# A change to a kernel

A Trainium2 kernel in raw Bass. Each change is traced through the code before it is run; then its result is given, and at the end why.

## The inputs

From the reference program:

~~~python
D_MODEL = 1024
BATCH = 1
SEQ = 512
DEPTH = 1
DEC_BATCH = 8
DEC_SEQ = 8
PAST_LEN = 4096
PAGE_SIZE = 128
BRANCH_W = 512
CHUNK = 128
GM_GROUPS = 8
GM_HD = BRANCH_W // GM_GROUPS
RW_HEADS = 8
RW_HD = BRANCH_W // RW_HEADS
RW_W_LORA = 64
RW_A_LORA = 64
RW_G_LORA = 128
RW_COLS = 3 * BRANCH_W + RW_W_LORA + RW_A_LORA + RW_G_LORA
XA_HEADS = 4
XA_HD = BRANCH_W // XA_HEADS
N_MEM = 256
N_BRANCH = 3
IN_COLS = 2 * BRANCH_W + RW_COLS + BRANCH_W + N_BRANCH * D_MODEL
IN_SPLITS = (BRANCH_W, 2 * BRANCH_W, 2 * BRANCH_W + RW_COLS, 3 * BRANCH_W + RW_COLS)
RW_SPLITS = (BRANCH_W, 2 * BRANCH_W, 3 * BRANCH_W, 3 * BRANCH_W + RW_W_LORA,
             3 * BRANCH_W + RW_W_LORA + RW_A_LORA)
N_GROUPS = 4
EXP_PER_GROUP = 8
EXP_TOPK = 2
EXP_FF = 512
RMS_EPS = 1e-6
LN_EPS = 1e-5
GN_EPS = 64e-5
kernel_name = "hybrid_gmlp_rwkv7_memxattn_hiermoe_step"
~~~

The reference program's inputs, by name, type and shape:

~~~text
x_prompt: float32 [1, 512, 1024]
x_sample: float32 [8, 8, 1024]
state_rwkv_S: float32 [1, 8, 8, 64, 64]
state_rwkv_shift: float32 [1, 8, 1792]
cache_mem_k: float32 [1, 8, 256, 4, 128]
cache_mem_v: float32 [1, 8, 256, 4, 128]
mem_prompt: float32 [1, 256, 1024]
norm1_g: float32 [1, 1024]
w_in: float32 [1, 1024, 6400]
gate_b: float32 [1, 3072]
gm_ln_g: float32 [1, 512]
gm_ln_b: float32 [1, 512]
gm_ws: float32 [1, 8, 128, 128]
gm_bs: float32 [1, 8, 128]
rw_mu: float32 [1, 1792]
rw_w0: float32 [1, 512]
rw_w2: float32 [1, 64, 512]
rw_a0: float32 [1, 512]
rw_a2: float32 [1, 64, 512]
rw_g2: float32 [1, 128, 512]
rw_k_k: float32 [1, 512]
rw_k_a: float32 [1, 512]
rw_r_k: float32 [1, 8, 64]
rw_lnx_g: float32 [1, 512]
rw_lnx_b: float32 [1, 512]
xa_wk: float32 [1, 1024, 512]
xa_wv: float32 [1, 1024, 512]
w_branch: float32 [1, 3, 512, 1024]
w_out: float32 [1, 1024, 1024]
norm2_g: float32 [1, 1024]
rg_w: float32 [1, 1024, 4]
rg_b: float32 [1, 4]
re_w: float32 [1, 4, 1024, 8]
re_b: float32 [1, 4, 8]
e_wg: float32 [1, 4, 8, 1024, 512]
e_wu: float32 [1, 4, 8, 1024, 512]
e_wd: float32 [1, 4, 8, 512, 1024]
final_g: float32 [1024]
~~~

## The kernel

This version passes the check below. Parts that the changes do not touch are left out, as marked.

~~~python
from contextlib import ExitStack
import concourse.bass as bass
import concourse.mybir as mybir
import numpy as np
from concourse.alu_op_type import AluOpType as ALU
ACT = mybir.ActivationFunctionType
AX = mybir.AxisListType
F32 = mybir.dt.float32
F32R = mybir.dt.float32r
I32 = mybir.dt.int32
U32 = mybir.dt.uint32
D = 1024
KD = D // 128
SEQ = 512
DB, DS = 8, 8
NS = DB * DS
NT = SEQ + NS
W = 512
NB = W // 128
# ... lines 20 to 24 left out
HD = 64
CH = 128
GG = 8
NM = 256
XH = 4
NG, NE = 4, 8
EX = NG * NE
# ... lines 32 to 46 left out
    def __init__(self, sem, names, ahead=0):
        self.sem, self.names, self.at, self.ahead = sem, list(names), {}, ahead
# ... lines 49 to 52 left out
    def done(self, instruction, name):
        assert self.names[self.next % len(self.names)] == name, (self.names[self.next % len(self.names)], name)
        self.next += 1
        instruction.then_inc(self.sem, 1)
    def wait(self, engine, name, i=0):
        value = i * len(self.names) + (self.ahead * len(self.names) + self.at[name])
        if isinstance(i, int):
            engine.wait_ge(self.sem, value)
        else:
            await_round(engine, self.sem, value)
# ... lines 63 to 66 left out
        self.engine, self.sem, self.base, self.n = engine, sem, 0, 0
# ... lines 68 to 80 left out
    def add(kind, src, width, parts, tiles=KD):
# ... lines 82 to 99 left out
def build(nc, x_prompt, x_sample, state_rwkv_S, state_rwkv_shift, cache_mem_k, cache_mem_v, mem_prompt,
# ... lines 101 to 106 left out
    with ctx:
# ... lines 108 to 113 left out
        def sb(name, shape, dtype=F32, at=None):
            n = 4
            for s in shape[1:]:
                n *= s
            return nc.alloc_sbuf_tensor_at(name, shape, dtype, offset=place(n) if at is None else at)
        def sem(name):
            return ctx.enter_context(nc.semaphore(name))
        banks8 = ctx.enter_context(nc.psum_tensor("bank", [128, 8, 512], F32))
        psum = [banks8[:, b, :] for b in range(8)]
# ... lines 123 to 133 left out
        ident = sb("ident", [128, 128])
        i64 = sb("i64", [128, 64])
        ones = sb("ones", [128, 128])
        before = sb("before", [128, 128])
# ... lines 138 to 160 left out
        o_xa = sb("o_xa", [128, NB, NT], F32, z + 18432)
        z3 = z + 27648
# ... lines 163 to 165 left out
        rows = sb("rows", [P_OK, 128], F32, z3 + 28672)
# ... lines 167 to 176 left out
        w2 = sb("w2a2", [128, W], F32, zs + 27904)
        g2 = sb("g2", [128, W], F32, zs + 29952)
# ... lines 179 to 212 left out
        ug = sb("ug", [128, 5, W], F32, z3)
        vg = sb("vg", [128, 5, W], F32, z3 + 10240)
        wn = sb("wn", [128, GG, CH], F32, z3 + 20480)
        wt = sb("wt", [128, GG, CH], F32, z3 + 24576)
        wsn = sb("wsn", [NS, GG, NS], F32, z3 + 28672)
        wst = sb("wst", [NS, GG, NS], F32, z3 + 30720)
        lng = sb("lng", [128, 2, W], F32, z3 + 32768)
# ... lines 220 to 231 stand in the diff
        prob = sb("prob", [128, XH, NM], F32, z3 + 47104)
        prt = sb("prt", [128, XH * 2, 128], F32, z3 + 51200)
        smx = sb("smx", [128, 4, XH], F32, z3 + 55296)
        assert z3 + 55360 <= 229368
# ... lines 236 to 321 left out
        kinds = [u[0] for u in units]
        first_unit = {k: kinds.index(k) for k in kinds}
        x_loaded = [sem(f"xrows{t}_loaded") for t in range(5)]
# ... lines 325 to 331 stand in the diff
        consts_ready = sem("consts_ready")
        Steps.constant = consts_ready
        hi_ready, lo_ready, unit_used = sem("hi_ready"), sem("lo_ready"), sem("unit_used")
# ... lines 335 to 356 left out
        dve_r = Steps(sem("dve_r"), ["prev"] + [("mixed", b) for b in MIX[0:6]] + [("sum", b) for b in range(NB)] + ["floor", "norm"]
                      + [("kkn", 0), ("b0", 0), ("kkn", 1), ("b0", 1), ("mixed", 0), ("kkn", 2), ("b0", 2), ("mixed", 1)]
                      + [("kkn", 3), ("b0", 3), ("mixed", 2), ("mixed", 3)] + [(w, b) for w in ("kf", "rk") for b in range(NB)]
                      + [("done", b) for b in range(NB)] + ["ends", "last"] + [("mixed", b) for b in range(8, 12)])
        pool_r = Steps(sem("pool_r"), [("last", b) for b in MIX])
# ... lines 362 to 383 left out
        dve_st = Steps(sem("dve_st"), ["bw"] + [("spread", b) for b in range(NB)] + [("s", 0)]
                       + [("scale", b) for b in range(NB)] + [("s", c) for c in range(1, NC)])
        pe_gn = Steps(sem("pe_gn"), [("mean", 0), ("bonus", 0), ("var", 0), ("scale", 0), ("g", 0), ("bonus", 1), ("g", 1),
                                     ("mean", 1, 0), ("mean", 1, 1), ("var", 1), ("scale", 1, 0), ("scale", 1, 1)])
# ... lines 388 to 394 left out
        act_g = Steps(sem("act_g"), ["w0", "w1", "ws", "root"] + [("o", t) for t in range(5)])
        dve_g = Steps(sem("dve_g"), ["var"] + [("vn", t) for t in range(5)] + [("o", t) for t in range(5)])
        pool_g = Steps(sem("pool_g"), ["zero", "causal"])
# ... lines 398 to 406 stand in the diff
        act_m = Steps(sem("act_m"), [("oh", n) for n in range(3)] + [("mh", d) for d in range(KD)])
        dve_m = Steps(sem("dve_m"), [("ol", n) for n in range(3)] + [("ml", d) for d in range(KD)])
        w_in_v = w_in[0].rearrange("(k p) n -> p k n", p=128)
# ... lines 410 to 426 left out
        dve_t = Steps(sem("dve_t"), ["sumsq", "ms", "rstd", "lg", "dg", "sel", "places", "rows", "lists", "addr", "de", "c12", "tab"])
        pool_t = Steps(sem("pool_t"), ["far", "rows", "xg"])
# ... lines 429 to 439 left out
        def moe_sp(sp):
# ... lines 441 to 447 left out
            sp.dma_start(fgb[:, :], final_g.rearrange("(a d) -> a d", a=1).to_broadcast([128, D])).then_inc(fg_loaded, 16)
# ... lines 449 to 474 left out
            for t in range(4):
                dve_f.wait(sp, ("y", t))
                sp.dma_start(y_prompt[0, 128 * t:128 * t + 128, :], h[:, t, :]).then_inc(stored, 16)
            dve_f.wait(sp, ("y", 4))
            sp.dma_start(y_sample.rearrange("b t d -> (b t) d"), h[0:NS, 4, :]).then_inc(stored, 16)
            sp.wait_ge(stored, 16 * (6 + NB + 5))
# ... lines 481 to 519 left out
        def out_act(act, c):
# ... lines 521 to 529 left out
            for t, (_, tn) in enumerate(TILES):
# ... lines 531 to 538 left out
                act_o.done(act.activation(sqj[0:tn, :], h[0:tn, t, 256 * c:256 * c + 256], ACT.Square,
                                          accum_out=ssqp[0:tn, c, t:t + 1]), ("sq", c, t))
# ... lines 541 to 581 left out
        def moe_pe(pe):
# ... lines 583 to 591 left out
            dve_t.wait(pe, "rows")
# ... lines 593 to 674 left out
        def moe_dve(dve, seq):
            pool_t.wait(dve, "rows")
# ... lines 677 to 696 left out
            def top(src, n):
                for t in range(5):
                    last = dve.max(mx[n][:, t, :], src[:, t, :])
                seq(last)
                for t in range(5):
                    last = dve.max_index(mi[n][:, t, :], mx[n][:, t, :], src[:, t, :])
# ... lines 703 to 714 left out
            for k in range(2):
                last = dve.scalar_tensor_tensor(eid[:, k, :], ix[:, 0, :], float(NE), ix[:, 1 + k, :], ALU.mult, ALU.add)
            seq(last)
            for k in range(2):
                last = dve.tensor_tensor(oh12[:, k, :, :], iota5(EX), wide(eid[:, k, :], EX), ALU.is_equal)
# ... lines 720 to 791 left out
        def moe_pool(pool, seq):
# ... lines 793 to 798 left out
            for n in range(2):
                for k in range(2):
                    last = pool.iota(row_i[:, n, k, :], [[256 * (n + 1), 5]], base=2 + 2 * n * k, channel_multiplier=2 * (n + 1))
# ... lines 802 to 840 left out
        def general_sp(sp):
            pe_m.wait(sp, ("d", EX - 1))
            with sp.If(some_overflow(sp)):
                with sp.Fori(0, EX) as e:
                    for n in range(3):
                        src = (wgu[n] if n < 2 else wdn)[bass.ds(e, 1)].rearrange("a p k f -> (a p) k f")
                        sp.dma_start(slots[n][:, :].rearrange("p (k n) -> p k n", k=4 if n < 2 else 2), src).then_inc(more_loaded, 16)
# ... lines 848 to 906 left out
        def _(sp):
            def load_unit(u):
# ... lines 909 to 922 left out
                src = {"in": w_in[0], "wk": xa_wk[0], "wv": xa_wv[0], "out": w_out[0]}[what]
# ... lines 924 to 929 left out
            def store(out, in_):
                sp.dma_start(out, in_).then_inc(stored, 16)
            for t in range(4):
                sp.dma_start(x_sb[:, t, :], x_prompt[0, 128 * t:128 * t + 128, :]).then_inc(x_loaded[t], 16)
                if t == 0:
                    sp.dma_start(g1b[:, :], norm1_g.to_broadcast([128, D])).then_inc(g1_loaded, 16)
# ... lines 936 to 941 left out
            for at, src in ((P_MU, rw_mu), (P_W0, rw_w0), (P_A0, rw_a0), (P_KK, rw_k_k), (P_KA, rw_k_a),
                            (P_RK, rw_r_k.rearrange("a h n -> a (h n)")), (P_GB, gate_b), (P_LG, rw_lnx_g), (P_LB, rw_lnx_b),
                            (P_G2, norm2_g)):
                v = src.rearrange("a (c p) -> (a c) p", p=128)
                sp.dma_start(rows[at:at + v.shape[0], :], v).then_inc(par_loaded, 16)
            sp.dma_start(okr[:, :], gm_bs[0]).then_inc(par_loaded, 16)
            load_units(1, 2, 3)
            for b in range(DB):
                sp.dma_start(bs_s[DS * b:DS * b + DS, :], gm_bs[0, :, 0:DS].rearrange("g t -> t g"),
# ... lines 951 to 962 left out
            sp.wait_ge(stored, 16 * (2 + NB))
# ... lines 964 to 967 left out
            sp.wait_ge(stored, 16 * (3 + NB))
            sp.dma_start(wn[:, :, :], gm_ws[0].rearrange("g t s -> t g s")).then_inc(gm_loaded, 16)
            sp.dma_start(lng[:, 0, :], gm_ln_g.to_broadcast([128, W])).then_inc(gm_loaded, 16)
            sp.dma_start(lng[:, 1, :], gm_ln_b.to_broadcast([128, W])).then_inc(gm_loaded, 16)
            pool_g.wait(sp, "zero")
            for b in range(DB):
                sp.dma_start(wsn[DS * b:DS * b + DS, :, DS * b:DS * b + DS],
                             gm_ws[0, :, 0:DS, 0:DS].rearrange("g t s -> t g s")).then_inc(diag_loaded, 16)
# ... lines 976 to 979 left out
            sp.wait_ge(stored, 16 * (4 + NB))
# ... lines 981 to 989 left out
            sp.dma_start(g2b[:, :], norm2_g.to_broadcast([128, D])).then_inc(g2_loaded, 16)
# ... lines 991 to 994 left out
            sp.dma_start(rb[:, 0:NG], rg_b.to_broadcast([128, NG])).then_inc(wr_loaded, 16)
            sp.dma_start(rb[:, NG:NG + EX], re_b.rearrange("a g e -> a (g e)").to_broadcast([128, EX])).then_inc(wr_loaded, 16)
            for n in range(2 * DB):
# ... lines 998 to 1009 stand in the diff
            sp.dma_start(tab_d.rearrange("(p n) a -> p (n a)", p=128), far[:, :]).then_inc(far_stored, 16)
            sp.wait_ge(unit_used, first_unit["out"])
            for t in range(4):
# ... lines 1013 to 1016 left out
        def _(pe):
            def unit(u):
# ... lines 1019 to 1025 left out
                if kind in ("rwkv", "q", "merge"):
                    def rows(tile0, wcols, nk, xh_, xl_, m):
# ... lines 1028 to 1037 left out
                    if kind == "merge":
                        b = (n // 2) % 3
                        rows(0, 0, KD, xn_(xnh), xn_(xnl), 0)
                        mm = rows(KD, 0, NB, lambda k, c: oh[:, NB * b + k, c], lambda k, c: ol[:, NB * b + k, c], 1)
                    else:
                        for m in range(2):
                            mm = rows(0, 128 * m, KD, xn_(xnh), xn_(xnl), m)
# ... lines 1045 to 1172 left out
            def scores(it):
                pair_ = PAIRS[it]
                if it == 0:
                    dve_r.wait(pe, "last")
# ... lines 1177 to 1196 left out
            def level(c, n):
                a, t, last = place_of[c][1], sx[set_of[c]], levels_of[c] - 1
# ... lines 1199 to 1266 left out
            def each_sample(bank, x, terms):
                for b in range(NB):
# ... lines 1269 to 1272 left out
                    for t in range(DB):
                        for p in (0, 64):
                            mm = pe.matmul(psum[bank][p:p + 64, 64 * b + DS * t:64 * b + DS * t + DS], s0t[p:p + 64, b, t, :],
                                           ra[p:p + 64, b, SMP, x, DS * t:DS * t + DS], start=False, stop=(t == DB - 1),
                                           skip_group_check=True)
# ... lines 1278 to 1290 left out
            def sample_s(b, bank):
                n = set_of[SMP]
                dve_st.wait(pe, ("scale", b))
                for lhs, rhs in ((us_t[:, b, :], bsp), (vb[n][:, 0, b, :], ksp)):
                    for p in (0, 64):
                        pe.matmul(psum[bank][p:p + 64, :], lhs[p:p + 64, :], rhs[p:p + 64, b, :, :], start=(rhs is bsp), stop=False,
                                  skip_group_check=True)
# ... lines 1298 to 1464 left out
            for g in range(GG):
                mm = pe.transpose(psum[2][0:NS, NS * g:NS * g + NS], wsn[:, g, :], ident[0:NS, 0:NS])
# ... lines 1467 to 1476 left out
            for t, (t0, tn) in enumerate(TILES):
# ... lines 1478 to 1480 left out
                for b in range(NB):
                    mm = pe.transpose(psum[t % 3][:, 128 * b:128 * b + tn], ug[0:tn, t, 128 * b:128 * b + 128],
                                      ident[0:tn, 0:tn])
# ... lines 1484 to 1489 left out
            for n, (m, g) in enumerate(MG):
                bank = psum[6 + n % 2]
                if n >= 2:
                    dve_x.wait(pe, ("lo", *MG[n - 2]))
                for k in range(4):
                    mm = pe.transpose(bank[:, 128 * k:128 * k + 128], mn[:, m, 512 * g + 128 * k:512 * g + 128 * k + 128],
                                      ident[:, :])
                pe_x.done(mm, ("mem", m, g))
            dve_x.wait(pe, ("lo", 1, 1))
# ... lines 1499 to 1502 left out
            for m in range(2):
                for x in range(XH):
                    mm = pe.transpose(psum[6 + m][:, 128 * x:128 * x + 128], kn[:, m, 128 * x:128 * x + 128], ident[:, :])
                pe_x.done(mm, f"kt{m}")
            act_x.wait(pe, "kt1")
            def score(t, t0, tn):
                for x in range(XH):
                    mm = pe.matmul(psum[x // 2][0:tn, NM * (x % 2):NM * (x % 2) + NM], qt[:, x, t0:t0 + tn], ktm[:, x, :],
                                   start=True, stop=True)
                pe_x.done(mm, ("score", t))
            for t in range(4):
                if t >= 1:
                    act_x.wait(pe, ("p", t - 1))
                    dve_x.wait(pe, ("max", t - 1))
                score(t, 128 * t, 128)
                idle_products(pe, 5, 18)
                dve_x.wait(pe, ("p", t))
                for n in range(8):
                    mm = pe.transpose(psum[2 + n // 4][:, 128 * (n % 4):128 * (n % 4) + 128],
                                      prob[:, n // 2, 128 * (n % 2):128 * (n % 2) + 128], ident[:, :])
                pe_x.done(mm, ("turned", t))
                act_x.wait(pe, ("turned", t))
                dve_x.wait(pe, ("turned", t))
                for x in range(XH):
                    for m in range(2):
                        mm = pe.matmul(psum[4][:, 128 * x:128 * x + 128], vn[:, m, 128 * x:128 * x + 128],
                                       prt[:, 2 * x + m, :], start=(m == 0), stop=(m == 1))
                pe_x.done(mm, ("o", t))
# ... lines 1531 to 1565 stand in the diff
            units_of("merge")
            dve_m.wait(pe, ("ml", KD - 2))
            units_of("out")
            moe_pe(pe)
# ... lines 1570 to 1582 left out
        def unit_low(u):
            _, _, _, c0, c1, tiles = units[u]
            return low[:, u % 4, 0:tiles * (c1 - c0)].rearrange("p (k n) -> p k n", n=c1 - c0)
        def loads_of(u):
# ... lines 1587 to 1592 stand in the diff
        def _(act):
            seq = Sequence(act, act_seq)
            upto = split_plan()
            def split(u):
# ... lines 1597 to 1599 left out
                act.activation(unit_high(u), unit_raw(u), ACT.Copy).then_inc(hi_ready, 1)
            dve_n1.wait(act, "clear")
            act_n1.done(act.activation(rstd[:, 6:7], rstd[:, 7:8], ACT.Sqrt), "table")
            def root(t):
                tn = TILES[t][1]
                act.wait_ge(x_loaded[t], 16)
                act_n1.done(act.activation(xq[0:tn, :], x_sb[0:tn, t, :], ACT.Square, accum_out=ssq[0:tn, t:t + 1]), ("sq", t))
                act_n1.wait(act, ("sq", t))
                act_n1.done(act.activation(rstd[:, t:t + 1], ssq[:, t:t + 1], ACT.Sqrt, bias=rstd[:, 7:8], scale=1.0 / D), ("root", t))
            def high(t):
                t0, tn = TILES[t]
                for g in range(2):
                    pe_n1.wait(act, ("turned", t, g))
                    act_n1.done(act.activation(xnh[:, 4 * g:4 * g + 4, t0:t0 + tn],
                                               psum[(2 * t + g) % 7][:, :].rearrange("p (k n) -> p k n", n=128)[:, :, 0:tn],
                                               ACT.Copy), ("hi", t, g))
# ... lines 1616 to 1625 left out
            act_n1.done(act.activation(par[:, 0:P_OK], psum[7][:, 0:P_OK], ACT.Copy), "par")
            act_n1.done(act.activation(bs_t[:, :], psum[7][:, 128:128 + GG], ACT.Copy), "bs")
            dve_n1.wait(act, "ok")
            def keep(b):
# ... lines 1630 to 1635 left out
                act.activation(mix[n % 2][:, 0:SEQ], pt[:, b, 1:SEQ + 1], ACT.Copy, scale=keep_)
                act_r.done(act.activation(mix[n % 2][:, SEQ:NT].rearrange("p (s t) -> p s t", t=DS), samples(b)[:, :, 1:DS + 1],
                                          ACT.Copy, scale=keep_), ("t", b))
            def decay_or_rate(n):
# ... lines 1640 to 1642 left out
                act.activation(dst[b][:, 0:SEQ], psum[6][:, :], ACT.Sigmoid, bias=par[:, c + b:c + b + 1])
                act_r.done(act.activation(dst[b][:, SEQ:NT], psum[7][:, 0:NS], ACT.Sigmoid, bias=par[:, c + b:c + b + 1]), (w, b))
            def square(b):
                dve_r.wait(act, ("mixed", NB + b))
                act_r.done(act.activation(sq[b][:, :], pt[:, NB + b, 0:NT], ACT.Square, scale=par[:, P_KK + b:P_KK + b + 1]), ("sq", b))
            for u in range(RWKV_UNITS):
                upto(min(u + 3, RWKV_UNITS), split)
                act.wait_ge(unit_used, u + 1)
                act.activation(two(pt[:, ROW0[u], 1:SEQ + 1]), rwkv_pair(u, 0)[:, :, 0:256], ACT.Copy)
                act_evac.done(act.activation(samples(ROW0[u])[:, :, 1:DS + 1],
                                             rwkv_pair(u, 0)[:, 1, 256:320].rearrange("p (s t) -> p s t", t=DS), ACT.Copy), u)
# ... lines 1654 to 1682 left out
                elif u == 4:
                    for b in range(NB):
                        dve_r.wait(act, ("b0", b))
                        act_r.done(act.activation(aa[b][:, :], aa[b][:, :], ACT.Identity, bias=par[:, P_OK + b:P_OK + b + 1],
                                                  scale=par[:, P_KA + b:P_KA + b + 1]), ("m", b))
# ... lines 1688 to 1692 left out
            def power(c, n):
# ... lines 1694 to 1697 left out
                if n < levels_of[c] - 2:
                    last = act.activation(t[:, 1:3, :, :], halves(2 * a), ACT.Copy)
                else:
                    last = act.activation(t[:, 2, :, :], halves(2 * a)[:, 1], ACT.Copy)
# ... lines 1702 to 1713 left out
            def turned_kt(it):
                pe_turn.wait(act, ("kt", it))
                for a, c in enumerate(PAIRS[it]):
                    last = act.activation(kt[set_of[c]][:, :, :], halves(5)[:, a], ACT.Copy)
                act_turn.done(last, ("kt", it))
            for it in range(ROUNDS):
# ... lines 1720 to 1722 left out
                for n in range(6):
# ... lines 1724 to 1769 left out
                    if it == 4:
# ... lines 1771 to 1776 left out
                        elif n == 4:
                            dve_gn.wait(act, ("unit", 0))
                            for b in range(NB):
                                last = act.activation(o_rw[:, b, 0:256], o_rw[:, b, 0:256], ACT.Identity,
                                                      bias=par[:, P_LB + b:P_LB + b + 1], scale=par[:, P_LG + b:P_LG + b + 1])
                            act_gn.done(last, ("affine", 0))
            pe_st.wait(act, "sfin")
            act_st.done(act.activation(sfin[:, :, :], heads3(psum[6][:, 0:256]), ACT.Copy), "sfin")
# ... lines 1785 to 1789 left out
            for n in range(2):
                dve_gn.wait(act, ("unit", 1, n))
                for b in (2 * n, 2 * n + 1):
                    last = act.activation(o_rw[:, b, 256:NT], o_rw[:, b, 256:NT], ACT.Identity,
                                          bias=par[:, P_LB + b:P_LB + b + 1], scale=par[:, P_LG + b:P_LG + b + 1])
                act_gn.done(last, ("affine", 1, n))
            for u in range(first_unit["u"], first_unit["v"] + 2):
                upto(u + 3, split)
                act.wait_ge(unit_used, u + 1)
                if u == first_unit["u"]:
                    act.wait_ge(stored, 16 * (3 + NB))
# ... lines 1801 to 1807 left out
            for n in range(2):
                pe_g.wait(act, f"w{n}")
                act_g.done(act.activation(wt[:, 4 * n:4 * n + 4, :], psum[n][:, :].rearrange("p (g n) -> p g n", n=128),
                                          ACT.Copy), f"w{n}")
            pe_g.wait(act, "ws")
            act_g.done(act.activation(wst[:, :, :], psum[2][0:NS, :].rearrange("p (g n) -> p g n", n=NS), ACT.Copy), "ws")
            dve_g.wait(act, "var")
            act_g.done(act.activation(mv[:, :, 1], mv[:, :, 1], ACT.Sqrt), "root")
            for t, (t0, tn) in enumerate(TILES):
                pe_g.wait(act, ("turned", t))
                act_g.done(act.activation(o_gm[:, :, t0:t0 + tn],
                                          psum[t % 3][:, :].rearrange("p (b n) -> p b n", n=128)[:, :, 0:tn], ACT.Copy), ("o", t))
            for u in range(first_unit["q"], first_unit["q"] + 2):
# ... lines 1821 to 1823 left out
                act.activation(two(qt[:, 2 * n, 0:SEQ]), prompt_of(u, 0), ACT.Copy)
                act_evac.done(act.activation(qt[:, 2 * n, SEQ:NT], sample_of(u, 0), ACT.Copy), u)
            for n, (m, g) in enumerate(MG):
                pe_x.wait(act, ("mem", m, g))
                act_x.done(act.activation(mth[:, 4 * g:4 * g + 4, 128 * m:128 * m + 128],
                                          psum[6 + n % 2][:, :].rearrange("p (k n) -> p k n", n=128), ACT.Copy), ("hi", m, g))
            for u in range(first_unit["wk"], first_unit["wv"] + 2):
                upto(min(u + 3, len(units)), split)
                if kinds[u] == "wk":
                    act.wait_ge(unit_used, u + 1)
                    act_evac.done(act.activation(kn[:, :, units[u][3]:units[u][4]],
                                                 psum[4 * (u % 2)][:, :].rearrange("p (m n) -> p m n", n=256), ACT.Copy), u)
            for m in range(2):
# ... lines 1837 to 1850 stand in the diff
                pe_x.wait(act, ("o", t))
                act_x.done(act.activation(o_xa[:, :, 128 * t:128 * t + 128],
                                          psum[4][:, :].rearrange("p (x t) -> p x t", t=128), ACT.Copy), ("o", t))
            for b in range(DB):
# ... lines 1855 to 1865 stand in the diff
                act_m.done(act.activation(oh[:, NB * n:NB * n + NB, :], o[:, :, :], ACT.Copy), ("oh", n))
            for u in range(first_unit["merge"], first_unit["out"]):
                upto(min(u + 3, len(units)), split)
# ... lines 1869 to 1871 left out
                bias = par[:, P_GB + KD * b + d:P_GB + KD * b + d + 1]
                if n >= 2:
                    dve_evac.wait(act, u - 2)
                act.activation(two(gate[n % 2][:, 0:SEQ]), prompt_of(u, 0), ACT.Sigmoid, bias=bias)
                act_evac.done(act.activation(gate[n % 2][:, SEQ:NT], sample_of(u, 0), ACT.Sigmoid, bias=bias), u)
                if b == 2:
                    dve_evac.wait(act, u)
                    act_m.done(act.activation(mh[:, d, :], mt[:, d, :], ACT.Copy), ("mh", d))
# ... lines 1880 to 1884 left out
        def _(dve):
# ... lines 1886 to 1894 left out
            def normed(t):
                tn = TILES[t][1]
                act_n1.wait(dve, ("root", t))
                seq(dve.reciprocal(rstd[:, t:t + 1], rstd[:, t:t + 1]))
# ... lines 1899 to 1922 left out
            for b in range(RB):
                last = dve.tensor_copy(samples(b)[:, :, 0], psum[6][:, DB * b:DB * b + DB])
            dve_r.done(last, "prev")
            def row9(ap):
                return ap.rearrange("p (c n) -> p c n", n=C)
            def mixed(b):
                t, mu = mix[MIX.index(b) % 2], par[:, P_MU + b:P_MU + b + 1]
                act_r.wait(dve, ("t", b))
                pool_r.wait(dve, ("last", b))
# ... lines 1932 to 1965 left out
                    dve_r.done(dve.tensor_tensor(bb[:, b, :], bb[:, b, :], sig[b][:, :], ALU.mult), ("done", b))
# ... lines 1967 to 2067 left out
            for it in range(ROUNDS):
# ... lines 2069 to 2075 left out
                for n in range(6):
# ... lines 2077 to 2096 left out
                    if it == 4:
# ... lines 2098 to 2110 left out
                        elif n == 4:
                            pe_gn.wait(dve, ("scale", 0))
# ... lines 2113 to 2130 left out
            dve_gn.done(dve.reciprocal(gnr[1][:, :, :], gnr[1][:, :, :]), ("inverse", 1))
            for n in range(2):
                pe_gn.wait(dve, ("scale", 1, n))
# ... lines 2134 to 2152 left out
            seq(dve.reciprocal(mv[:, :, 1], mv[:, :, 1]))
# ... lines 2154 to 2158 left out
            for t, (_, tn) in enumerate(TILES):
# ... lines 2160 to 2162 left out
                bias = (bs_s if t == 4 else bs_t)[0:tn, :].unsqueeze(2).to_broadcast([tn, GG, HD])
                seq(dve.tensor_tensor(heads3(gtmp[0:tn, :]), heads3(psum[3 + t][0:tn, :]), bias, ALU.add))
                dve_g.done(dve.tensor_tensor(ug[0:tn, t, :], ug[0:tn, t, :], gtmp[0:tn, :], ALU.mult), ("o", t))
            for u in range(first_unit["q"], first_unit["q"] + 2):
                upto(u + 3, split)
                dve.wait_ge(unit_used, u + 1)
                if u == first_unit["q"]:
                    act_g.wait(dve, ("o", 4))
                    dve.wait_ge(stored, 16 * (4 + NB))
                n = units[u][1]
                dve.tensor_copy(two(qt[:, 2 * n + 1, 0:SEQ]), prompt_of(u, 1))
                dve_evac.done(dve.tensor_copy(qt[:, 2 * n + 1, SEQ:NT], sample_of(u, 1)), u)
            for n, (m, g) in enumerate(MG):
                act_x.wait(dve, ("hi", m, g))
                cut = (slice(None), slice(4 * g, 4 * g + 4), slice(128 * m, 128 * m + 128))
                dve_x.done(dve.tensor_tensor(mtl[cut], psum[6 + n % 2][:, :].rearrange("p (k n) -> p k n", n=128),
                                             mth[cut].bitcast(F32), ALU.subtract), ("lo", m, g))
            for u in range(first_unit["wk"], first_unit["wv"] + 2):
                upto(min(u + 3, len(units)), split)
                if kinds[u] == "wv":
# ... lines 2183 to 2203 stand in the diff
            for x in range(XH):
                last = dve.tensor_copy(qm[:, x, :].rearrange("p (b n) -> p b n", n=NS + DS)[:, :, 0:DS],
                                       qt[:, x, SEQ:NT].rearrange("p (b n) -> p b n", n=DS))
            dve_x.done(last, "qm")
            for b in range(DB):
# ... lines 2209 to 2218 stand in the diff
                                             ALU.subtract), ("ol", n))
            for u in range(first_unit["merge"], first_unit["out"]):
                upto(min(u + 3, len(units)), split)
                act_evac.wait(dve, u)
# ... lines 2223 to 2229 left out
                dve.tensor_tensor(two(dst[:, 0:SEQ]), two(gate[n % 2][:, 0:SEQ]), prompt_of(u, 1), ALU.mult)
                last = dve.tensor_tensor(dst[:, SEQ:NT], gate[n % 2][:, SEQ:NT], sample_of(u, 1), ALU.mult)
                if b > 0:
                    seq(last)
                    last = dve.tensor_tensor(mt[:, d, :], mt[:, d, :], prod[:, :], ALU.add)
                dve_evac.done(last, u)
# ... lines 2236 to 2245 left out
            dve_o.done(dve.tensor_tensor(wr[:, :, :], wr[:, :, :], par[:, P_G2:P_G2 + KD].unsqueeze(2).to_broadcast([128, KD, NG + EX]),
# ... lines 2247 to 2255 left out
        def _(pool):
# ... lines 2257 to 2260 left out
            seq(pool.memset(ident[:, :], 0.0))
            select(ident[:, :], [[-1, 128]], 0, 1, ALU.not_equal, 1.0)
# ... lines 2263 to 2273 left out
            for p in (0, 64):
                select(own[p:p + 64, :], [[-DS, DB]], 0, 1, ALU.is_ge, 0.0)
                select(own[p:p + 64, :], [[DS, DB]], DS - 1, -1, ALU.is_ge, 0.0)
            for m, sign, op in ((low_s, 1, ALU.is_gt), (up[:, :, 1, :], -1, ALU.is_gt), (up[:, :, 0, :], -1, ALU.is_ge)):
# ... lines 2278 to 2280 left out
                seq(pool.tensor_tensor(m[:, 1, :].rearrange("p (b s) -> p b s", s=DS), m[:, 0, :].rearrange("p (b s) -> p b s", s=DS),
                                       own[:, :].unsqueeze(2).to_broadcast([128, DB, DS]), ALU.mult))
            seq(pool.memset(restart[:, :], 1.0))
            seq(pool.memset(restart[:, 0:SEQ:C], 0.0))
            pool.memset(restart[:, SEQ:NT:DS], 0.0).then_inc(consts_ready, 1)
            pe_r.wait(pool, "shift_in")
            pool.memset(e1[:, :, 0:NC * (C + 1):C + 1], 1.0).then_inc(ones_ready, 1)
            pool.memset(e1[:, :, NC * (C + 1):E1W:DS + 1], 1.0).then_inc(ones_ready, 1)
            for b in MIX:
                u, m = unit_of_row[b]
                (dve_evac if m else act_evac).wait(pool, u)
                pool_r.done(pool.tensor_copy(ends_p[:, b, :], pt[:, b, SEQ:585:9]), ("last", b))
            dve_gn.wait(pool, ("o", 1, 1))
            pool.wait_ge(stored, 16 * (3 + NB))
            pool_g.done(pool.memset(wsn[:, :, :], 0.0), "zero")
            pool.wait_ge(gm_loaded, 16 * (3 + DB))
            seq(pool.affine_select(out=wn[:, :, :], in_=wn[:, :, :], compare_op=ALU.is_ge, fill=0.0, base=0,
                                   pattern=[[0, GG], [-1, CH]], channel_multiplier=1))
# ... lines 2299 to 2304 stand in the diff
        "rw_a2", "rw_g2", "rw_k_k", "rw_k_a", "rw_r_k", "rw_lnx_g", "rw_lnx_b", "xa_wk", "xa_wv", "w_branch",
        "w_out", "norm2_g", "rg_w", "rg_b", "re_w", "re_b", "e_wg", "e_wu", "e_wd", "final_g"]
_OUTS = [(1, SEQ, D), (DB, DS, D), (1, 1, 2 * NB, HD, HD), (1, 1, RW), (1, 1, NM, XH, 128), (1, 1, NM, XH, 128),
         (1, DB, 2 * NB, HD, HD), (1, DB, RW), (1, DB, DS, W)]
# ... lines 2309 to 2324 left out
~~~

## The check

Each version is built for the chip and then run in the instruction-level simulator with its race detector on. The run must end, and the outputs must be finite and agree with the reference within bounds. A version can fail by a data race, a semaphore race, a deadlock, NaN or inf, wrong values, a read of memory that it has not written, or a refusal by the build. The simulator fills memory that was never written with NaN and refuses most reads of bytes that still belong to an earlier tile.

## Change 1, to the kernel above

~~~diff
--- before.py
+++ after.py
@@ -220,12 +220,14 @@
         bst = sb("bst", [128, 5, 6], F32, z3 + 36864)
         mv = sb("mv", [128, 5, 2], F32, z3 + 36992)
         gtmp = sb("gtmp", [128, W], F32, z3 + 37056)
+        KVS = 6
         qt = sb("qt", [128, XH, NT], F32, z3)
         mn = sb("mn", [128, 2, D], F32, z3 + 9216)
-        qm = sb("qm", [128, XH, NT], F32, z3 + 9216)
         mth = sb("mth", [128, KD, NM], F32R, z3 + 18432)
         mtl = sb("mtl", [128, KD, NM], F32R, z3 + 26624)
-        kvs = sb("kvs", [128, 4, 2, W], F32, z3 + 18432)
+        kvs = sb("kvs", [128, KVS, 2, W], F32, z3 + 18432)
+        prm = sb("prm", [128, 2 * XH, NT], F32, z3)
+        qm = prm[:, XH:2 * XH, :]
         kn = sb("kn", [128, 2, W], F32, z3 + 34816)
         vn = sb("vn", [128, 2, W], F32, z3 + 38912)
         ktm = sb("ktm", [128, XH, NM], F32, z3 + 43008)
@@ -325,7 +327,8 @@
         g1_loaded, par_loaded = sem("g1_loaded"), sem("par_loaded")
         rw_loaded, gm_loaded, diag_loaded, mem_loaded = sem("rw_loaded"), sem("gm_loaded"), sem("diag_loaded"), sem("mem_loaded")
         s0_loaded, x2_loaded = sem("s0_loaded"), sem("x2_loaded")
-        kv_loaded = [sem(f"kv_loaded{n}") for n in range(4)]
+        kv_loaded = [sem(f"kv_loaded{n}") for n in range(KVS)]
+        prm_clear = sem("prm_clear")
         slot_loaded = [sem(f"slot{n}_loaded") for n in range(4)]
         stored = sem("stored")
         pool_seq, act_seq, dve_seq = sem("pool_seq"), sem("act_seq"), sem("dve_seq")
@@ -398,9 +401,9 @@
         MG = [(m, g) for m in range(2) for g in range(2)]
         pe_x = Steps(sem("pe_x"), [("mem", *x) for x in MG] + ["kt0", "kt1"]
                      + [(w, t) for t in range(4) for w in ("score", "turned", "o")]
-                     + [("skt", b) for b in range(DB)] + ["sscore"] + ["sturned"])
+                     + [("skt", b) for b in range(DB)] + ["sscore", "sturned", "sback"])
         act_x = Steps(sem("act_x"), [("hi", *x) for x in MG] + ["kt0", "kt1"] + [(w, t) for t in range(4) for w in ("p", "turned", "o")]
-                      + [("skt", b) for b in range(DB)] + ["sp", "sturned", "so"])
+                      + [("skt", b) for b in range(DB)] + ["sp", "sturned", "sv", "so"])
         pe_v = Steps(sem("pe_v"), [("v", b) for b in range(DB)])
         dve_x = Steps(sem("dve_x"), [("lo", *x) for x in MG] + [(w, t) for t in range(4) for w in ("max", "p", "turned")]
                       + ["qm"] + [("skt", b) for b in range(DB)] + ["smax", "sp", "sturned"])
@@ -998,12 +1001,17 @@
                 src = (cache_mem_k if n < DB else cache_mem_v)[0, n % DB].rearrange("(m p) h d -> p m (h d)", p=128)
                 if n == 0:
                     sp.wait_ge(unit_used, first_unit["wv"] + 2)
-                if n >= 4:
-                    if n - 4 < DB:
-                        pe_x.wait(sp, ("skt", n - 4))
+                elif n == 4:
+                    pe_x.wait(sp, "kt1")
+                    sp.wait_ge(stored, 16 * (6 + NB))
+                elif n == 5:
+                    pe_x.wait(sp, ("o", 3))
+                elif n >= KVS:
+                    if n - KVS < DB:
+                        pe_x.wait(sp, ("skt", n - KVS))
                     else:
-                        pe_v.wait(sp, ("v", n - 4 - DB))
-                sp.dma_start(kvs[:, n % 4, :, :], src).then_inc(kv_loaded[n % 4], 16)
+                        pe_v.wait(sp, ("v", n - KVS - DB))
+                sp.dma_start(kvs[:, n % KVS, :, :], src).then_inc(kv_loaded[n % KVS], 16)
             for u in range(21, len(units)):
                 load_unit(u)
             pool_t.wait(sp, "far")
@@ -1531,35 +1539,42 @@
             act_x.wait(pe, ("o", 3))
             dve_x.wait(pe, "qm")
             for b in range(DB):
-                pe.wait_ge(kv_loaded[b % 4], 16 * (b // 4 + 1))
+                pe.wait_ge(kv_loaded[b % KVS], 16 * (b // KVS + 1))
                 if b >= 1:
                     act_x.wait(pe, ("skt", b - 1))
                     dve_x.wait(pe, ("skt", b - 1))
                 for x in range(XH):
                     for m in range(2):
                         mm = pe.transpose(psum[6 + x // 2][:, NM * (x % 2) + 128 * m:NM * (x % 2) + 128 * m + 128],
-                                          kvs[:, b % 4, m, 128 * x:128 * x + 128], ident[:, :])
+                                          kvs[:, b % KVS, m, 128 * x:128 * x + 128], ident[:, :])
                 pe_x.done(mm, ("skt", b))
                 act_x.wait(pe, ("skt", b))
                 dve_x.wait(pe, ("skt", b))
                 for x in range(XH):
-                    mm = pe.matmul(psum[x // 2][0:NS, NM * (x % 2):NM * (x % 2) + NM], qm[:, x, NS * b:NS * b + NS],
-                                   ktm[:, x, :], start=(b == 0 and x % 2 == 0), stop=(b == DB - 1), skip_group_check=True)
+                    mm = pe.matmul(psum[0][64 * (x % 2):64 * (x % 2) + 64, NM * (x // 2):NM * (x // 2) + NM], qm[:, x, NS * b:NS * b + NS],
+                                   ktm[:, x, :], start=(b == 0 and x // 2 == 0), stop=(b == DB - 1), skip_group_check=True)
             pe_x.done(mm, "sscore")
             idle_products(pe, 5, 18)
             dve_x.wait(pe, "sp")
-            for n in range(8):
-                mm = pe.transpose(psum[2][:, NS * n:NS * n + NS], prob[0:NS, n // 2, 128 * (n % 2):128 * (n % 2) + 128],
-                                  ident[0:NS, 0:NS])
+            for n in range(4):
+                mm = pe.transpose(psum[2 + n // 2][:, 128 * (n % 2):128 * (n % 2) + 128], prob[:, n // 2, 128 * (n % 2):128 * (n % 2) + 128],
+                                  ident[:, :])
             pe_x.done(mm, "sturned")
             act_x.wait(pe, "sturned")
+            dve_x.wait(pe, "sturned")
             for b in range(DB):
-                pe.wait_ge(kv_loaded[b % 4], 16 * (b // 4 + 3))
-                for x in range(XH):
-                    for m in range(2):
-                        mm = pe.matmul(psum[4][:, NS * x + DS * b:NS * x + DS * b + DS], kvs[:, b % 4, m, 128 * x:128 * x + 128],
-                                       prt[:, 2 * x + m, DS * b:DS * b + DS], start=(m == 0), stop=(m == 1))
+                n = DB + b
+                pe.wait_ge(kv_loaded[n % KVS], 16 * (n // KVS + 1))
+                for m in range(2):
+                    for x in range(XH):
+                        mm = pe.matmul(psum[4][64 * (x % 2):64 * (x % 2) + 64, 128 * (x // 2):128 * (x // 2) + 128],
+                                       prm[:, XH * m + x, NS * b:NS * b + NS], kvs[:, n % KVS, m, 128 * x:128 * x + 128],
+                                       start=(b == 0 and m == 0 and x // 2 == 0), stop=(b == DB - 1 and m == 1), skip_group_check=True)
                 pe_v.done(mm, ("v", b))
+            act_x.wait(pe, "sv")
+            for g in range(2):
+                mm = pe.transpose(psum[6][:, 128 * g:128 * g + 128], prob[:, 0, 128 * g:128 * g + 128], ident[:, :])
+            pe_x.done(mm, "sback")
             idle_products(pe, 5, 40)
             act_x.wait(pe, "so")
             dve_m.wait(pe, ("ol", 2))
@@ -1587,6 +1602,10 @@
             return sum(16 * (2 if kinds[n] == "merge" else 1) for n in range(u % 4, u + 1, 4))
         def samples(b):
             return pt[:, b, SEQ + 1:585].rearrange("p (s t) -> p s t", t=DS + 1)
+        def own_rows(m, g):
+            return prm[:, XH * m + 2 * g:XH * m + 2 * g + 2, :].rearrange("p x (b n) -> p x b n", n=NS + DS)[:, :, :, 0:DS]
+        def turned_rows(m, g):
+            return psum[2 + g][:, 128 * m:128 * m + 128].rearrange("p (x b t) -> p x b t", x=2, t=DS)
         def heads3(ap):
             return ap.rearrange("p (h n) -> p h n", n=64)
         @block.scalar
@@ -1837,14 +1856,14 @@
                 pe_x.wait(act, f"kt{m}")
                 act_x.done(act.activation(ktm[:, :, 128 * m:128 * m + 128],
                                           psum[6 + m][:, :].rearrange("p (x n) -> p x n", n=128), ACT.Copy), f"kt{m}")
-            def exps(name, tn):
+            def exps(name, rows):
                 dve_x.wait(act, ("max", name) if name is not None else "smax")
-                for x in range(XH):
-                    e = act.activation(prob[0:tn, x, :], psum[x // 2][0:tn, NM * (x % 2):NM * (x % 2) + NM], ACT.Exp,
-                                       bias=smx[0:tn, 1, x:x + 1], scale=128 ** -0.5, accum_out=smx[0:tn, 2, x:x + 1])
+                for x in range(rows):
+                    e = act.activation(prob[:, x, :], psum[x // 2][:, NM * (x % 2):NM * (x % 2) + NM], ACT.Exp,
+                                       bias=smx[:, 1, x:x + 1], scale=128 ** -0.5, accum_out=smx[:, 2, x:x + 1])
                 act_x.done(e, ("p", name) if name is not None else "sp")
             for t in range(4):
-                exps(t, 128)
+                exps(t, XH)
                 pe_x.wait(act, ("turned", t))
                 act_x.done(act.activation(prt[:, 0:4, :], psum[2][:, :].rearrange("p (n t) -> p n t", t=128), ACT.Copy),
                            ("turned", t))
@@ -1855,11 +1874,16 @@
                 pe_x.wait(act, ("skt", b))
                 act_x.done(act.activation(ktm[:, 0:2, :], psum[6][:, :].rearrange("p (x n) -> p x n", n=NM), ACT.Copy),
                            ("skt", b))
-            exps(None, NS)
+            exps(None, XH // 2)
             pe_x.wait(act, "sturned")
-            act_x.done(act.activation(prt[:, :, 0:NS], psum[2][:, :].rearrange("p (n t) -> p n t", t=NS), ACT.Copy), "sturned")
+            act.wait_ge(prm_clear, 1)
+            for m in range(2):
+                last = act.activation(own_rows(m, 0), turned_rows(m, 0), ACT.Copy)
+            act_x.done(last, "sturned")
             pe_v.wait(act, ("v", DB - 1))
-            act_x.done(act.activation(o_xa[:, :, SEQ:NT], psum[4][:, 0:XH * NS].rearrange("p (x t) -> p x t", t=NS),
+            act_x.done(act.activation(prob[:, 0, :], psum[4][:, 0:256], ACT.Copy), "sv")
+            pe_x.wait(act, "sback")
+            act_x.done(act.activation(o_xa[:, :, SEQ:NT], psum[6][:, 0:XH * NS].rearrange("p (x t) -> p x t", t=NS),
                                       ACT.Copy), "so")
             act_x.wait(act, "so")
             for n, o in enumerate((o_gm, o_rw, o_xa)):
@@ -2183,21 +2207,20 @@
                     dve.wait_ge(unit_used, u + 1)
                     dve_evac.done(dve.tensor_copy(vn[:, :, units[u][3]:units[u][4]],
                                                   psum[4 * (u % 2)][:, :].rearrange("p (m n) -> p m n", n=256)), u)
-            def maxima(tn, name):
-                for g in range(2):
-                    last = dve.tensor_reduce(smx[0:tn, 0, 2 * g:2 * g + 2],
-                                             psum[g][0:tn, :].rearrange("p (x n) -> p x n", n=NM), AX.X, ALU.max)
+            def maxima(rows, name):
+                for g in range(rows // 2):
+                    last = dve.tensor_reduce(smx[:, 0, 2 * g:2 * g + 2], psum[g][:, :].rearrange("p (x n) -> p x n", n=NM), AX.X, ALU.max)
                 seq(last)
-                dve_x.done(dve.tensor_scalar(smx[0:tn, 1, :], smx[0:tn, 0, :], -(128 ** -0.5), None, ALU.mult), name)
-            def normalise(tn, name):
-                seq(dve.reciprocal(smx[0:tn, 3, :], smx[0:tn, 2, :]))
-                dve_x.done(dve.tensor_tensor(prob[0:tn, :, :], prob[0:tn, :, :],
-                                             smx[0:tn, 3, :].unsqueeze(2).to_broadcast([tn, XH, NM]), ALU.mult), name)
+                dve_x.done(dve.tensor_scalar(smx[:, 1, 0:rows], smx[:, 0, 0:rows], -(128 ** -0.5), None, ALU.mult), name)
+            def normalise(rows, name):
+                seq(dve.reciprocal(smx[:, 3, 0:rows], smx[:, 2, 0:rows]))
+                dve_x.done(dve.tensor_tensor(prob[:, 0:rows, :], prob[:, 0:rows, :],
+                                             smx[:, 3, 0:rows].unsqueeze(2).to_broadcast([128, rows, NM]), ALU.mult), name)
             for t in range(4):
                 pe_x.wait(dve, ("score", t))
-                maxima(128, ("max", t))
+                maxima(XH, ("max", t))
                 act_x.wait(dve, ("p", t))
-                normalise(128, ("p", t))
+                normalise(XH, ("p", t))
                 pe_x.wait(dve, ("turned", t))
                 dve_x.done(dve.tensor_copy(prt[:, 4:8, :], psum[3][:, :].rearrange("p (n t) -> p n t", t=128)), ("turned", t))
             seq(dve.memset(qm[:, :, :], 0.0))
@@ -2209,10 +2232,14 @@
                 pe_x.wait(dve, ("skt", b))
                 dve_x.done(dve.tensor_copy(ktm[:, 2:4, :], psum[7][:, :].rearrange("p (x n) -> p x n", n=NM)), ("skt", b))
             pe_x.wait(dve, "sscore")
-            maxima(NS, "smax")
+            maxima(XH // 2, "smax")
             act_x.wait(dve, "sp")
-            normalise(NS, "sp")
-            dve_x.done(dve.tensor_copy(smx[0:NS, 0, :], smx[0:NS, 1, :]), "sturned")
+            normalise(XH // 2, "sp")
+            pe_x.wait(dve, "sturned")
+            dve.wait_ge(prm_clear, 1)
+            for m in range(2):
+                last = dve.tensor_copy(own_rows(m, 1), turned_rows(m, 1))
+            dve_x.done(last, "sturned")
             for n, o in enumerate((o_gm, o_rw, o_xa)):
                 act_m.wait(dve, ("oh", n))
                 dve_m.done(dve.tensor_tensor(ol[:, NB * n:NB * n + NB, :], o[:, :, :], oh[:, NB * n:NB * n + NB, :].bitcast(F32),
@@ -2299,6 +2326,8 @@
             pool.wait_ge(diag_loaded, 16 * DB)
             pool_g.done(pool.affine_select(out=wsn[:, :, :], in_=wsn[:, :, :], compare_op=ALU.is_ge, fill=0.0, base=0,
                                            pattern=[[0, GG], [-1, NS]], channel_multiplier=1), "causal")
+            dve_x.wait(pool, "qm")
+            pool.memset(prm[:, 0:XH, :], 0.0).then_inc(prm_clear, 1)
             moe_pool(pool, seq)
 _INS = ["x_prompt", "x_sample", "state_rwkv_S", "state_rwkv_shift", "cache_mem_k", "cache_mem_v", "mem_prompt",
         "norm1_g", "w_in", "gate_b", "gm_ln_g", "gm_ln_b", "gm_ws", "gm_bs", "rw_mu", "rw_w0", "rw_w2", "rw_a0",
~~~

### Trace

1. Hunks, in order.
   - Tiles: `KVS = 6`; `kvs` grows from 4 to 6 slots at z3+18432; new `prm` [128, 8, 576] at z3; `qm` becomes `prm[:, XH:2 * XH, :]`.
   - Semaphores: six `kv_loaded`, new `prm_clear`.
   - Steps: `pe_x` gains "sback", `act_x` gains "sv".
   - SP: load ring of 6 with new waits at n = 4 and 5.
   - PE: sample scores in bank 0 on two partition halves; four turns into banks 2 and 3; value products in bank 4 with `prm` stationary; "sback" into bank 6.
   - ACT and DVE: `own_rows`, `turned_rows`; `exps`, `maxima`, `normalise` take a row count; new "sturned", "sv", "so" copies.
   - Pool: waits "qm", then clears `prm[:, 0:XH, :]`.

2. Bytes. `qt` is 4·576·4 = 9216, so it covers z3..9216. `prm` is 18432 bytes and ends at 18432, where `kvs` starts. `qm` keeps its old address, 9216. `kvs` is 6·4096 = 24576 and ends at 43008, the start of `ktm`. Slot 4 is 34816..38912, exactly `kn`; slot 5 is 38912..43008, exactly `vn`. The tail assertion is unchanged.

3. Can the slot 4 load overwrite a live `kn`? PE's last read is the transposes ending in "kt1", which SP waits for. The other reader is the output store, covered by `sp.wait_ge(stored, 16 * (6 + NB))`. The final wait is `16 * (6 + NB + 5)`, with five y stores, so 6+NB is every earlier store, the `kn` and `vn` ones included.

4. Could that wait hang because a store is issued later on SP? The store lines are left out. The printed waits climb 2+NB, 3+NB, 4+NB, and two memory outputs remain. After the ring SP has only unit loads, the table store on `far_stored`, four unprinted lines 1013 to 1016 that must also hold the next block's decorator, and `moe_sp`. The stores most naturally sit in 981 to 989. The printed lines show no blocker, but this remains a small uncertainty.

5. Slot 5 waits `("o", 3)`, PE's last read of `vn`; its store was covered at n = 4. Program order on SP carries that wait forward.

6. Ring by hand. n=6 uses slot 0 and waits skt 0; n=12 slot 0 waits skt 6, and key 6 is in slot 0; n=13 slot 1 waits skt 7. n=14 slot 2 waits v 0, whose data was n=8 in slot 2; n=15 slot 3 waits v 1, n=9. PE waits: b=0 16, b=5 16, b=6 on slot 0 32; values n=8 on slot 2 give 16·2, n=12 on slot 0 48, n=15 on slot 3 48. Each semaphore has one DMA in flight, because the reuse wait follows PE's own wait for the earlier fill. No mixed counts arise.

7. Who fills `prm` before PE reads it? Half m=1 is `qm`, zeroed by DVE; half m=0 is zeroed by Pool. Own positions are 72b..72b+7. PE reads 64b..64b+63, which holds 72b = 64b+8b, so output row 8b+t is the only block filled for that b. The stale query values in half m=1 lie at exactly those positions, and `own_rows` overwrites them for all x: ACT does x 0 and 1, DVE does x 2 and 3, for both m.

8. Is Pool's clear ordered after the readers of `qt`? It waits dve_x "qm". DVE finished the copies from `qt` there, and had earlier waited pe_x ("turned", 3), which follows score(3). Sample queries have no later printed reader. `idle_products` has an unprinted body; nothing printed says it reads `qt`.

9. Does the new Pool wait close a cycle? "qm" on DVE needs the prompt attention only. Pool's "causal" comes before the wait. `moe_pool` now begins later; SP asks for "far" only after n = 15, already past "qm". ACT and DVE both wait for `prm_clear` after "qm", so progress exists.

10. Scores. x=0 writes partitions 0-63, x=1 partitions 64-127, both columns 0-255 with start at b=0. The PSUM page of the Trainium skill says the clear covers the bank over the quadrants written, so x=0 clears quadrants 0-1 and x=1 clears 2-3. x=2 and x=3 write columns 256-511 without start on clear bits and overwrite; trips b=1..7 accumulate. No start recurs. Column tiles 0 and 64 with full K stay in one row tile; the Trainium skill's TensorE page takes the column tile from the output's start partition, so 64 is legal for M=64. Bank 0's old readers are closed by the waits on ("o", 3) and "qm".

11. Softmax. `maxima(2)` runs one trip, reducing bank 0 as [128, 2, 256] into `smx[:, 0, 0:2]`. `exps(None, 2)` reads `psum[0]` only, since x // 2 is 0. `normalise(2)` touches `prob[:, 0:2, :]`. All 128 rows are written, so there is no unwritten read.

12. Turns. n=0 gives bank 2 columns 0-127 from row group 0, m=0; n=1 bank 2, m=1; n=3 bank 3, m=1. `turned_rows(m, g)` takes bank 2+g, columns 128m, split as (x 2, b 8, t 8), matching partition 64(x%2)+8b+t. `own_rows(m, g)` takes `XH * m + 2 * g`, so head 2g+(x%2). Shapes agree at [128, 2, 8, 8]. ACT reads bank 2 and DVE bank 3, so no bank is shared. Their earlier prompt reads were waited on by PE at ("turned", 3).

13. Value products. Start is at b=0, m=0, x=0 and 1, on separate quadrants; x=2, 3 overwrite clear bits in columns 128-255. All later terms accumulate, including m=1. PE waits both "sturned" steps, so both writers of `prm` are ordered, and Pool's clear before them. Bank 4's old reader is ACT ("o", 3), waited for.

14. Return. ACT waits v 7, then copies `psum[4][:, 0:256]` into `prob[:, 0, :]`. PE's reads of `prob` ended at "sturned", which ACT waited for. PE waits "sv" and transposes into bank 6, last read by ACT at skt 7, also waited for. Output column is 128g+64(x%2)+row = 64x+row, and the final copy splits `(x t)` with t=64. Heads and rows land correctly. ACT reads only after "sback".

15. Step lists. PE issues "sscore", "sturned", "sback"; ACT "sp", "sturned", "sv", "so"; DVE "smax", "sp", "sturned". All match, so the builder's assertion holds. The deleted dummy `smx` copy had no reader of its own.

16. Could a later tile collide with the longer life of 34816..43008? Value loads finish before v 7. PE, ACT and DVE proceed to merge only after "so" or "oh", which follow it. Layouts of the later tiles are left out.

17. Weighing. No fault was found. The riskiest access is the slot 4 load over `kn`, closed by `sp.wait_ge(stored, 16 * (6 + NB))` after "kt1"; next is Pool's clear over `qt`, closed by `dve_x.wait(pool, "qm")`. The forecast is that the version passes, with the remaining doubt in unprinted store and tile lines.

Verdict before the run: it passes the check (chance of passing: 85 in 100).

### Result

The version passed the check. It also gave the right result on a Trainium2 chip.

## Why change 1 passed

A near version read memory that it had not written, or went out of bounds:

~~~text
RuntimeError: Attempt to read data for sbuf tensor prm_153 (id: 110) accessed memory that's potentially conflicting with
  - qm_149 (line 118, 
~~~

From that version to this one:

~~~diff
--- before.py
+++ after.py
@@ -224,9 +224,9 @@
         qt = sb("qt", [128, XH, NT], F32, z3)
         mn = sb("mn", [128, 2, D], F32, z3 + 9216)
-        qm = sb("qm", [128, XH, NT], F32, z3 + 9216)
         mth = sb("mth", [128, KD, NM], F32R, z3 + 18432)
         mtl = sb("mtl", [128, KD, NM], F32R, z3 + 26624)
         kvs = sb("kvs", [128, KVS, 2, W], F32, z3 + 18432)
         prm = sb("prm", [128, 2 * XH, NT], F32, z3)
+        qm = prm[:, XH:2 * XH, :]
         kn = sb("kn", [128, 2, W], F32, z3 + 34816)
         vn = sb("vn", [128, 2, W], F32, z3 + 38912)
~~~

The easiest place to break is the upper half of `prm`. PE reads `prm[:, XH * m + x, NS * b:NS * b + NS]`, 64 columns, but `own_rows` writes only 8 of them per b. For m=1 the other 56 must be zeros, and nothing clears them under the name `prm`: Pool clears `prm[:, 0:XH, :]` only. The zeros come from `seq(dve.memset(qm[:, :, :], 0.0))`. That serves because `qm = prm[:, XH:2 * XH, :]` makes it a write to `prm` itself.

The near version gave `qm` its own tensor at `z3 + 9216`. The bytes are the same: `prm` starts at z3 and its row XH is 4·576·4 = 9216 bytes in. Its message refuses a read of `prm_153` as conflicting with `qm_149`. The reading instruction is not printed; likely it is PE's m=1 value product. The rule is the check's refusal of bytes that still belong to an earlier tile, and the message shows it goes by tensor, not by address.

The lower half lies over `qt`, but there Pool rewrites all four rows under `prm`, after `dve_x.wait(pool, "qm")`. ACT and DVE wait for `prm_clear` before filling it. The near version on a chip: not run.

The trace in hindsight. Step 7 decided it: it named both writers of the zeros and showed that each 64-column read holds one 8-column block. It credited the m=1 zeros to `qm` without saying why a write under that name counts for `prm`; step 1 recorded the alias and step 2 the unchanged address, and the near run shows that the address alone would not do. Step 17 ranked the `kn` slot as riskiest instead. Steps 4 and 5 rested on left-out stores, step 8 on the body of `idle_products`, step 16 on unprinted layouts; the pass shows that none of these stopped this version in the check, and the reported chip run gave the right result.

To carry over. When a new buffer reuses zeros that another name wrote at the same address, check that the older name is a slice of the new tensor or that the new tensor's own writes cover every element read.
